# Hybrid layer: windowed pooling, forget-gated causal attention, gated output projections

A Trainium2 kernel in raw Bass, and a series of changes to it. Each change is traced through the code, then its result is given.

The kernel projects a normalised input in jobs of four 128-column weight chunks: four pooling groups, eight attention head pairs, the output projections and a closing embedding gate. Float32 operands are split into a high and a low part, and the tensor engine sums three products into the two halves of `pj`, which the scalar and vector engines empty. During `attend` the pieces of the next job's projection are spread over 19 steps as filler between score tiles, transposes and value products, following `PLAN` or, for the last pair, `PLAN_LATE`. Weights pass through two slots: `raw_in` counts loads, `w_hi_done` and `w_lo_done` count the split parts, `pj_ready` counts finished halves and `pj_free` emptied ones. The output halves are squared and summed as they are emptied, then normalised by `root` and `inverse`, scaled, split again and fed to the gate.

## The inputs

The reference program's inputs, by name, type and shape:

~~~text
x: float32 [1, 1024, 1024]
p: float32 [1, 1, 1024, 256]
norm_pre: float32 [1, 1024]
norm_post: float32 [1, 1024]
w_in: float32 [1, 1024, 6160]
b_f: float32 [1, 16]
w_pool: float32 [1, 4, 256, 256]
pool_scale: float32 [1, 1024]
w_out: float32 [1, 2048, 1024]
w_pg: float32 [1, 1024, 1024]
w_pe: float32 [1, 256, 1024]
~~~

## The kernel

This version passes the check below. Parts that the changes do not touch are left out, as marked.

~~~python
from contextlib import ExitStack
import concourse.bass as bass
from concourse import mybir
F32 = mybir.dt.float32
F32R = mybir.dt.float32r
BF16 = mybir.dt.bfloat16
ACT = mybir.ActivationFunctionType
ALU = mybir.AluOpType
P = 128
D = 1024
S = 1024
KB = D // P
TB = S // P
HALF = 512
HEADS = 16
DH = 64
PAIRS = HEADS // 2
WINDOWS = (2, 4, 8, 16)
GROUPS = len(WINDOWS)
PAD = max(WINDOWS)
PLE = 256
PB = PLE // P
EPS = 1e-6
SCALE = DH ** -0.5
MASKED = -1e30
COL_Q, COL_K, COL_V, COL_Z = 0, D, 2 * D, 3 * D
COL_F = 4 * D
COL_U = COL_F + HEADS
COL_ZP = COL_U + D
JOB_PAIR = GROUPS
JOB_OUT_POOL = JOB_PAIR + PAIRS
JOB_OUT_ATTN = JOB_OUT_POOL + KB // 4
JOB_PG = JOB_OUT_ATTN + KB // 4
def first_half(job):
    return 2 + 8 * job
TILES = 2 * TB
STEPS = TILES + 3
QUADS = {}
# ... lines 39 to 41 left out
NQUADS = 2 + len(QUADS)
PLAN = [2, 2, 2, 1, 1, 1, 2, 2, 2, 2, 1, 2, 1, 1, 2, 2, 2, 2, 2]
PLAN_LATE = [1, 2, 2, 2, 1, 1, 2, 2, 2, 2, 1, 2, 1, 1, 2, 2, 2, 2, 2]
for _plan in (PLAN, PLAN_LATE):
    assert len(_plan) == STEPS and sum(_plan) == 4 * 2 * (KB // 2)
def quad_first(n):
    return (n - 2, 1) in QUADS
def pieces(plan, n):
    at = sum(plan[:n])
    return [(i // 8, i // 4 % 2, 2 * (i % 4)) for i in range(at, at + plan[n])]
FIRST_UNITS = ((0, 0), (1, 0), (0, 1), (1, 1))
def mix_blocks(n):
    at = 4 * (n + 1)
    return [divmod(i, KB) for i in range(at, min(at + 4, 2 * KB))]
def quad_blocks(n, q):
    return range(4 * q, min(4 * q + 4, n % TB + 1))
def hymba_kernel(nc, x, p, norm_pre, norm_post, w_in, b_f, w_pool, pool_scale, w_out, w_pg, w_pe, ramp, out):
    with ExitStack() as ctx:
        def sem(name):
            return ctx.enter_context(nc.semaphore(name))
        def psum(name, shape):
            return ctx.enter_context(nc.psum_tensor(name, shape, F32))
# ... lines 64 to 73 left out
        def sb(name, shape, dt=F32):
            t, place[0] = at(name, shape, dt, place[0])
            return t
# ... lines 77 to 86 left out
        mask_b = sb("mask_b", [P, P], BF16)
        ones = sb("ones", [P, P])
        gpost = sb("gpost", [P, KB])
        pscale = sb("pscale", [P, KB])
        ramp_sb = sb("ramp_sb", [P, GROUPS, PAD])
        bf_sb = sb("bf_sb", [HEADS, 1])
        ssq = sb("ssq", [P, TB])
        rms = sb("rms", [P, TB])
        rinv = sb("rinv", [P, TB])
        eps_sb = sb("eps_sb", [P, 1])
        wait_sb = sb("wait_sb", [P, 1])
        wait_act = sb("wait_act", [P, 1])
        wait_pool = sb("wait_pool", [P, 2])
        neg_max = sb("neg_max", [P, 3])
        den = sb("den", [P, 3])
        rden = sb("rden", [P, 3])
        pv_tmp = sb("pv_tmp", [P, 2, 2 * P])
        pe_raw = sb("pe_raw", [P, 2, PB, P])
        pe_h = sb("pe_h", [P, 2, PB, P], F32R)
        pe_l = sb("pe_l", [P, 2, PB, P], F32R)
        region = place[0]
        q_st, k_st = [], []
        for i in range(2):
            q_st.append(sb(f"q_st{i}", [P, 2, S], F32R))
            k_st.append(sb(f"k_st{i}", [P, 2, S], F32R))
# ... lines 112 to 139 left out
        mix_dram = nc.dram_tensor("mix_scratch", [2 * KB, P, S], F32).ap()
        c8_dram = nc.dram_tensor("c8_scratch", [HEADS, S], F32).ap()
# ... lines 142 to 227 left out
        def f32(t):
            return t.bitcast(F32)
        def half(h):
            return slice(h * HALF, (h + 1) * HALF)
        def chunk_col(job, c, pool):
            if pool:
                return job * 256 + ((COL_U if c < 2 else COL_ZP) + P * (c % 2))
            return job * P + (COL_Z, COL_Q, COL_K, COL_V)[c]
        block = ctx.enter_context(nc.Block())
        @block.sync
        def _(sp):
            def load_w(slot, src, split):
                if split is not None:
                    sp.wait_ge(w_lo_done, split)
                sp.dma_start(w_raw[:, slot], src.rearrange("(k p) c -> p k c", p=P)).then_inc(raw_in[slot], 16)
            def load_in(job, c, pool):
                m = (job if pool else job + GROUPS) * 4 + (1 + c)
                split = m - 1 if pool else None if c == 1 else m if c == 0 else m - 1
                load_w((1 + c) % 2, w_in[0, :, bass.ds(chunk_col(job, c, pool), P)], split)
            def load_out(j):
                rows = slice(D, 2 * D) if j < KB else slice(0, D)
                load_w((1 + j) % 2, w_out[0, rows, (j % KB) * P:(j % KB + 1) * P], 4 * JOB_OUT_POOL + j)
            def load_pg(db, par):
                load_w((1 + par) % 2, w_pg[0, :, bass.ds(db * P, P)], db + 4 * JOB_PG)
# ... lines 252 to 263 left out
            def load_wp(g):
                sp.dma_start(wp_raw, w_pool[0, bass.ds(g, 1)].rearrange("g (c p) n -> p (g c) n", p=P)).then_inc(wp_in, 16)
# ... lines 266 to 292 left out
            def load_cb(pair, hd):
                sp.dma_start(cb[:, hd], c8_dram[bass.ds(pair * 2 + hd, 1), :].broadcast_to([P, S]))\
                  .then_inc(cb_in[hd], 16)
# ... lines 296 to 337 left out
            def load_p(i):
                sp.dma_start(p_raw[:], p[0, 0, i * HALF:(i + 1) * HALF].rearrange("(b t) c -> t b c", t=P)).then_inc(p_in, 16)
            def load_pe(db, par):
                sp.dma_start(pe_raw[:, par], w_pe[0, :, bass.ds(db * P, P)].rearrange("(k p) c -> p k c", p=P))\
                  .then_inc(pe_in[par], 16)
# ... lines 343 to 346 left out
            for i in range(TB):
                sp.wait_ge(pj_ready, first_half(JOB_OUT_ATTN) + 2 * i)
                sp.dma_start(x_raw[:, i % 2], x[0, i * P:(i + 1) * P]).then_inc(xr_in[i % 2], 16)
                if i == 0:
# ... lines 351 to 358 left out
            def store_out(u, db, h, b):
                sp.wait_ge(ost_done, u + 1)
                sp.dma_start(out[0, half(h), bass.ds(db * P, P)].rearrange("(b t) c -> t b c", t=P),
                             gate[:, 1, half(b)].rearrange("p (b c) -> p b c", c=P)).then_inc(out_stored[b], 16)
            def gate_loads(db, par):
                load_pg(db + 2, par)
                sp.wait_ge(pe_lo, db + 1)
                load_pe(db + 2, par)
# ... lines 367 to 380 left out
        def _(pe):
            def three(bank, a_h, a_l, b_h, b_l, start, stop, done=None):
                pe.matmul(bank, a_h, b_h, start=start, stop=False)
                pe.matmul(bank, a_h, b_l, start=False, stop=False)
                last = pe.matmul(bank, a_l, b_h, start=False, stop=stop)
                if done is not None:
                    last.then_inc(done, 1)
            def project_f(h, k0, k1):
                for k in range(k0, k1):
                    three(pj[0:HEADS, h], w_h[:, 0, k, 0:HEADS], w_l[:, 0, k, 0:HEADS], hn_h[:, k, half(h)],
                          hn_l[:, k, half(h)], k == 0, k == KB - 1, pj_ready if k == KB - 1 else None)
            def project(slot, h, k0, k1, moving):
                m_h, m_l = moving
                for k in range(k0, k1):
                    three(pj[:, h], w_h[:, slot, k], w_l[:, slot, k], m_h[:, k, half(h)], m_l[:, k, half(h)],
                          k == 0, k == KB - 1, pj_ready if k == KB - 1 else None)
            def piece(job, c, h, k0, k1, moving=(hn_h, hn_l)):
                if k0 == 0:
                    if h == 0:
                        pe.wait_ge(w_lo_done, job * 4 + (c + 2))
                    pe.wait_ge(pj_free, job * 8 + (2 * c + h + 1))
                project((1 + c) % 2, h, k0, k1, moving)
            def transpose_quad(dst, blocks):
                for n, b in enumerate(blocks):
                    last = pe.transpose(dst[:, n, :], b, ident[:])
                return last
# ... lines 407 to 416 left out
            for i in range(TB):
                turn_x(i)
                if i > TB // 2:
                    if i == TB // 2 + 1:
                        pe.wait_ge(w_lo_done, 1)
                        pe.wait_ge(xt_lo, TB)
                    k = 2 * (i - TB // 2 - 1)
# ... lines 424 to 427 left out
            def linear(g):
                pe.wait_ge(pooled, g * 2 + 2)
                pe.wait_ge(wp_lo, g + 1)
                for dc in range(2):
                    for h in range(2):
                        for c in range(2):
                            three(ps_bank[:, 2 * dc + h], wp_h[:, c, dc * P:(dc + 1) * P], wp_l[:, c, dc * P:(dc + 1) * P],
                                  pooled_h[:, c, half(h)], pooled_l[:, c, half(h)], c == 0, c == 1, lin_ready if c else None)
            def job(j):
                for c in range(4):
                    for h in range(2):
                        piece(j, c, h, 0, KB)
# ... lines 440 to 446 left out
            def scores(pair, par, n):
                hd, i = divmod(n, TB)
                t = slice(i * P, (i + 1) * P)
                if i == 0:
                    pe.wait_ge(ksw_in[hd], pair * 32 + 32)
                if n >= 2:
                    pe.wait_ge(s_shifted, pair * TILES + (n - 1))
                width = (i + 1) * P
                for c0 in range(0, width, HALF):
                    c1 = min(c0 + HALF, width)
                    diagonal = c1 == width
                    pe.matmul(ps[:, n % 2, c0:c1], q_st[par][:, hd, t], k_st[par][:, hd, c0:c1], start=True, stop=False)
                    pe.matmul(ps[:, n % 2, c0:c1], q_st[par][:, hd, t], k_sw[:, hd, c0:c1], start=False, stop=not diagonal)
                    if diagonal:
                        pe.matmul(ps[:, n % 2, c1 - P:c1], ident_b[:], mask_b[:], start=False, stop=True)\
                          .then_inc(s_ready, 1)
            def turn(pair, n, q):
                at_ = pair * NQUADS + QUADS[(n, q)]
                pe.wait_ge(p_ready, pair * TILES + (n + 1))
                pe.wait_ge(t_lo, at_)
                transpose_quad(pt, [e_sb[:, n % 3, b * P:(b + 1) * P] for b in quad_blocks(n, q)]).then_inc(t_ready, 1)
            def turn_v(pair, q):
                if q == 0:
                    pe.wait_ge(pj_free, pair * 8 + (2 + 8 * GROUPS + 8))
                else:
                    pe.wait_ge(t_lo, pair * NQUADS + q)
                transpose_quad(pt, [vT[:, b * P:(b + 1) * P] for b in range(4 * q, 4 * q + 4)]).then_inc(t_ready, 1)
            def values(pair, G):
                hd, g = divmod(G, TB // 2)
                last_quad = QUADS[(2 * G + 1, 1 if 2 * g + 1 >= 4 else 0)]
                pe.wait_ge(t_lo, pair * NQUADS + (last_quad + 1))
                if G >= 1:
                    pe.wait_ge(pv_added, pair * 8 + G)
                top = 2 * g + 1
                for b in range(top + 1):
                    c0 = P if b == top else 0
                    pe.matmul(pv[:, G % 2, c0:], v_s[:, b, hd], pt_h[G % 2][:, b, c0:], start=(b == 0), stop=False)
                    last = pe.matmul(pv[:, G % 2, c0:], v_s[:, b, hd], pt_l[G % 2][:, b, c0:], start=False, stop=(b == top))
                last.then_inc(pv_ready, 1)
            def attend(pair, par, plan, last=False):
                for n in range(STEPS):
                    fill = [(c, h, k, k + 2) for c, h, k in pieces(plan, n)]
                    if quad_first(n):
                        ahead = 2 if n % 2 else 3
                        fill = [(c, h, k, k + 1) for c, h, k0, k1 in fill for k in (k0, k0 + 1)]
                    def filler():
                        if fill:
                            c, h, k0, k1 = fill.pop(0)
                            if last and c == 0:
                                pe.wait_ge(mix_lo_even, h * (KB // 2) + k0 // 2 + 1)
                                pe.wait_ge(mix_lo_odd, h * (KB // 2) + k0 // 2 + 1)
                            piece(pair + (JOB_PAIR + 1), c, h, k0, k1)
                    if quad_first(n):
                        turn(pair, n - 2, 0)
                    if n < TILES:
                        if n == 0:
                            pe.wait_ge(pj_free, pair * 8 + (first_half(JOB_PAIR) + 6))
                        scores(pair, par, n)
                    if 3 <= n < TILES + 2 and not quad_first(n):
                        turn(pair, n - 2, 0)
                    for _ in range(ahead if quad_first(n) else 2 if n == 0 else 1):
                        filler()
                    if n < 2:
                        turn_v(pair, n)
                    elif n == 2:
                        turn(pair, 0, 0)
                    elif quad_first(n):
                        turn(pair, n - 2, 1)
                    elif n == STEPS - 1:
                        values(pair, (n - 4) // 2)
                    while fill:
                        filler()
                    if n >= 4 and n % 2 == 0 and n < STEPS - 1:
                        values(pair, (n - 4) // 2)
# ... lines 521 to 539 left out
            def sum_squares(h):
                pe.wait_ge(sq_summed, 2 * KB - 1 + h)
                for i in range(4 * h, 4 * h + 4):
                    last = pe.matmul(pj[:, h, i:i + 1], gate[:, 1, i * P:(i + 1) * P], ones[:, 0:1], start=True, stop=True)
                last.then_inc(ssum_ready, 1)
            def spread(h):
                pe.wait_ge(diag_done, h + 1)
                pe.matmul((pt[:], pv_bank)[h].rearrange("p b t -> p (b t)"), ones[:], gate[:, 0, half(h)], start=True, stop=True)\
                  .then_inc(rr_spread, 1)
# ... lines 549 to 565 left out
            piece(JOB_PG - 1, 3, 1, KB - 1, KB, attn)
            def embed(db, par, h, done=None):
                bank = ps_bank[:, 2 * par + h]
                if h == 0:
# ... lines 570 to 577 left out
            sum_squares(1)
            def gate_half(slot, h, b, first=False, done=None, k0=0, k1=KB):
                for k in range(k0, k1):
                    if first:
# ... lines 582 to 590 left out
            for u, (db, h) in enumerate(FIRST_UNITS):
                if u < 2:
                    pe.wait_ge(w_lo_done, 4 * JOB_PG + 2 + db)
                else:
                    pe.wait_ge(sig_done, u - 1)
# ... lines 596 to 603 left out
            with pe.Fori(1, KB // 2) as a:
                for par in range(2):
                    for h in range(2):
                        u = a * 4 + (2 * par + h)
                        if h == 0:
                            pe.wait_ge(w_lo_done, a * 2 + (4 * JOB_PG + 2 + par))
                        pe.wait_ge(sig_done, u - 1)
                        gate_half((1 + par) % 2, h, h)
# ... lines 612 to 617 left out
        def _(act):
            def split_hi(slot, loads):
                act.wait_ge(raw_in[slot], loads * 16)
                act.activation(w_h[:, slot], w_raw[:, slot], ACT.Copy).then_inc(w_hi_done, 1)
            def split_next(job, c):
                act.wait_ge(pj_ready, job * 8 + (2 * c + 2))
                split_hi(c % 2, job * 2 + (c // 2 + 2))
            def x_quads(i):
# ... lines 626 to 632 left out
            for i in range(TB):
# ... lines 634 to 639 left out
                if i == 4:
                    act.wait_ge(raw_in[0], 16)
                    act.activation(w_h[:, 0, :, 0:HEADS], w_raw[:, 0, :, 0:HEADS], ACT.Copy).then_inc(w_hi_done, 1)
            x_quads(TB - 2)
            x_quads(TB - 1)
            split_hi(1, 1)
            act.wait_ge(pj_free, 2)
            act.activation(gate[0:HEADS, 1], gate[0:HEADS, 0], ACT.Abs).then_inc(f_act, 1)
            act.wait_ge(f_act, 1)
            act.activation(gate[0:HEADS, 1], gate[0:HEADS, 1], ACT.Exp, scale=-1.0).then_inc(f_act, 1)
            act.wait_ge(f_act, 2)
            act.activation(gate[0:HEADS, 1], gate[0:HEADS, 1], ACT.Ln, bias=1.0).then_inc(f_act, 1)
            def z_half(job, c, h, dst):
                act.wait_ge(pj_ready, job * 8 + (3 + 2 * c + h))
                act.activation(dst, pj[:, h], ACT.Tanh, scale=0.5).then_inc(z_tanh, 1)
            def pool_job(g, first=False):
# ... lines 656 to 670 left out
            with act.Fori(1, GROUPS) as g:
                pool_job(g)
            def evacuate(pair, par, stored, c, h):
                if c == 0 and h == 0:
                    act.wait_ge(gate_stored[par], stored * 16)
                if c == 0:
                    z_half(pair + JOB_PAIR, c, h, gate[:, par, half(h)])
                elif c < 3:
                    act.wait_ge(pj_ready, pair * 8 + (first_half(JOB_PAIR) + 1 + 2 * c + h))
                    for hd in range(2):
                        rows = slice(DH * hd, DH * hd + DH)
                        act.activation((q_st, k_st)[c - 1][par][rows, hd, half(h)], pj[rows, h], ACT.Copy).then_inc(pj_hi, 1)
            for c in range(4):
                split_next(GROUPS, c)
                for h in range(2):
                    evacuate(0, 0, GROUPS, c, h)
            def quad_hi(pair, n, q):
                act.wait_ge(t_ready, pair * NQUADS + (QUADS[(n, q)] + 1))
                G = n // 2
                if G >= 2 and n % 2 == 0 and q == 0:
                    act.wait_ge(pv_ready, pair * 8 + (G - 1))
                bs = quad_blocks(n, q)
                act.activation(pt_h[G % 2][:, bs[0]:bs[-1] + 1, (n % 2) * P:(n % 2 + 1) * P], pt[:, 0:len(bs)], ACT.Copy)\
                   .then_inc(t_hi, 1)
# ... lines 695 to 703 left out
            def v_copy(pair, G):
                hd = G // 4
                act.wait_ge(pv_ready, pair * 8 + (G + 1))
                if G >= 2:
                    act.wait_ge(attn_gated, pair * 8 + (G - 1))
                act.activation(pv_tmp[DH * hd:DH * hd + DH, G % 2], pv[DH * (1 - hd):DH * (1 - hd) + DH, G % 2], ACT.Copy)\
                   .then_inc(pv_copied, 1)
            def mix_high_pool(y, h):
                act.wait_ge(mix_in[h][y], 16)
                act.activation(hn_h[:, y, half(h)], hn_l_raw[:, y, half(h)], ACT.Copy).then_inc(mix_hi, 1)
            def mix_high_attn(y):
# ... lines 715 to 717 left out
                else:
                    act.wait_ge(mix_in[0][y], 32)
                    act.activation(at_h[:, y], at_l_raw[:, y], ACT.Copy).then_inc(mix_hi, 1)
            def out_copy_pool(c, h, job):
                act.wait_ge(pj_ready, first_half(job) + 2 * c + h + 1)
                act.activation(mixed[:, 4 * (job - JOB_OUT_POOL) + c, half(h)], pj[:, h], ACT.Copy).then_inc(pj_free, 1)
            def attend(pair, nxt, par, stored, plan, last=False):
                def finished(n):
                    for c, h, k0 in pieces(plan, n) if n >= 0 else []:
                        if k0 == KB - 2:
                            if last:
                                out_copy_pool(c, h, JOB_OUT_POOL)
                            else:
                                evacuate(nxt, 1 - par, stored, c, h)
                for n in range(STEPS):
                    fill = pieces(plan, n)
                    if 3 <= n < TILES + 2:
                        quad_hi(pair, n - 2, 0)
                    if n >= 5 and n % 2:
                        v_copy(pair, (n - 5) // 2)
                    finished(n - 1)
                    if quad_first(n):
                        quad_hi(pair, n - 2, 1)
                    if n < TILES:
                        exps(pair, n)
                    if n < 2:
                        v_hi(pair, n)
                    elif n == 2:
                        quad_hi(pair, 0, 0)
                    for h, y in mix_blocks(n) if last else []:
                        mix_high_pool(y, h)
                    for c, h, k0 in fill:
                        if (h, k0) == (0, 0):
                            split_next(pair + (JOB_PAIR + 1), c)
                v_copy(pair, (STEPS - 5) // 2)
                finished(STEPS - 1)
            with act.Fori(0, 3) as a:
                attend(a * 2, a * 2 + 1, 0, a + GROUPS, PLAN)
                attend(a * 2 + 1, a * 2 + 2, 1, a + (GROUPS + 1), PLAN)
            attend(PAIRS - 2, PAIRS - 1, 0, 3 + GROUPS, PLAN)
            for h, y in mix_blocks(-1):
                mix_high_pool(y, h)
            attend(PAIRS - 1, None, 1, None, PLAN_LATE, True)
            for c in range(4):
                split_next(JOB_OUT_POOL + 1, c)
                for y in range(3 * c, min(3 * c + 3, KB)):
                    mix_high_attn(y)
                for h in range(2):
                    out_copy_pool(c, h, JOB_OUT_POOL + 1)
            def turned_again(a, c):
                for q in range(2):
                    act.wait_ge(xr_t, a * 8 + (2 * c + q + 1))
                    act.activation(xT[:, 4 * q:4 * q + 4, bass.ds(a * HALF + c * P, P)],
                                   ps_bank[:, 2 * (c % 2) + q].rearrange("p (b t) -> p b t", t=P), ACT.Copy)\
                       .then_inc(xr_done, 1)
                if c in (1, 2):
# ... lines 774 to 776 left out
            def split_pg(par, loads):
                split_hi((1 + par) % 2, loads)
            def pe_part(par, loads):
                act.wait_ge(pe_in[par], loads * 16)
                act.activation(pe_h[:, par], pe_raw[:, par], ACT.Copy).then_inc(pe_hi, 1)
# ... lines 782 to 787 left out
            def root(h):
                act.wait_ge(ssum_ready, h + 1)
                act.activation(rms[:, 4 * h:4 * h + 4], pj[:, h, 4 * h:4 * h + 4], ACT.Sqrt, bias=eps_sb[:], scale=1.0 / D)\
                   .then_inc(rr_done, 1)
            act.activation(wait_act[:], eps_sb[:], ACT.Sqrt)
            root(0)
            def h_high(n):
                h, k = divmod(n, KB)
                act.wait_ge(h_added, n + 1)
                act.activation(at_h[:, k, half(h)], mixed[:, k, half(h)], ACT.Copy).then_inc(h_hi, 1)
# ... lines 798 to 800 left out
                    act.wait_ge(oT_t, u - 1)
                act.activation(gate[:, 0, half(b)], pj[:, b], ACT.Sigmoid).then_inc(sig_done, 1)
            def out_copy(u, b, first=False):
                act.wait_ge(oT_t, u + 1)
                if not first:
                    act.wait_ge(out_stored[b], u * 8 - 8 * b)
                act.activation(gate[:, 1, half(b)].rearrange("p (b c) -> p b c", c=P), (pt[:], pv_bank)[b], ACT.Copy)\
                   .then_inc(ost_done, 1)
            for n in range(2 * KB):
                if n == 1:
                    act.wait_ge(pj_ready, first_half(JOB_PG))
                    split_pg(1, 2 * JOB_PG + 2)
                if n == 4:
                    root(1)
                h_high(n)
                if n == 8:
                    sigmoid(0, 0, True)
                if n == 12:
                    sigmoid(1, 1, True)
            sigmoid(2, 0)
            split_pg(0, 2 * JOB_PG + 2)
            pe_part(0, 2)
            out_copy(0, 0, True)
            sigmoid(3, 1)
            split_pg(1, 2 * JOB_PG + 3)
# ... lines 826 to 843 left out
        def _(pool):
            pool.memset(ident[:], 0.0).then_inc(consts, 1)
            pool.memset(ident_b[:], 0.0).then_inc(consts, 1)
            pool.memset(mask_b[:], 0.0).then_inc(consts, 1)
            pool.memset(ones[:], 1.0).then_inc(consts, 1)
            pool.wait_ge(consts, 4)
            for t in (ident, ident_b):
# ... lines 851 to 854 left out
            def lo(slot, m):
                pool.wait_ge(w_hi_done, m + 1)
                pool.tensor_tensor(w_l[:, slot], w_raw[:, slot], f32(w_h[:, slot]), ALU.subtract).then_inc(w_lo_done, 1)
            pool.wait_ge(g_in, 16)
            for i in range(1, TB, 2):
                pool.wait_ge(x_in[i], 16)
                pool.tensor_tensor(xg[:, i // 2], x_all[:, i], g_pre, ALU.mult).then_inc(xg_done, 1)
                if i == 5:
                    pool.wait_ge(w_hi_done, 1)
                    f_cols = (slice(None), 0, slice(None), slice(0, HEADS))
                    pool.tensor_tensor(w_l[f_cols], w_raw[f_cols], f32(w_h[f_cols]), ALU.subtract).then_inc(w_lo_done, 1)
            lo(1, 1)
            def job_lo(j, c):
                lo(c % 2, j * 4 + (c + 2))
            def pool_job(g):
                job_lo(g, 0)
                pool.wait_ge(wp_hi, g + 1)
                pool.tensor_tensor(wp_l, wp_raw, f32(wp_h), ALU.subtract).then_inc(wp_lo, 1)
                for c in range(1, 4):
                    job_lo(g, c)
            with pool.Fori(0, GROUPS) as g:
                pool_job(g)
            def swap_k(par, hd):
                pool.dma_start(k_sw[DH:P, hd], k_st[par][0:DH, hd]).then_inc(ksw_in[hd], 16)
                pool.dma_start(k_sw[0:DH, hd], k_st[par][DH:P, hd]).then_inc(ksw_in[hd], 16)
            def pair_weights(pair, par):
                for c in range(4):
                    job_lo(pair + (JOB_PAIR + 1), c)
                pool.wait_ge(pj_free, pair * 8 + (first_half(JOB_PAIR + 1) + 6))
                pool.wait_ge(s_ready, pair * TILES + TB)
                pool.tensor_tensor(wait_pool[:, 0:1], ones[:, 0:1], ones[:, 0:1], ALU.subtract)
                swap_k(1 - par, 0)
                pool.wait_ge(s_ready, pair * TILES + TILES)
                pool.tensor_tensor(wait_pool[:, 1:2], ones[:, 0:1], ones[:, 0:1], ALU.subtract)
                swap_k(1 - par, 1)
            for c in range(4):
                job_lo(JOB_PAIR, c)
            pool.wait_ge(pj_free, first_half(JOB_PAIR) + 6)
            swap_k(0, 0)
            swap_k(0, 1)
            with pool.Fori(0, 3) as a:
                pair_weights(a * 2, 0)
                pair_weights(a * 2 + 1, 1)
            pair_weights(PAIRS - 2, 0)
            def mix_low_attn(y):
                pool.wait_ge(mix_hi, 2 * KB + y + 1)
                pool.tensor_tensor(at_l[:, y], at_l_raw[:, y], f32(at_h[:, y]), ALU.subtract).then_inc(mix_lo_even, 1)
            for h in range(2):
                for y in range(0, KB, 2):
                    pool.wait_ge(mix_hi, KB * h + y + 1)
                    pool.tensor_tensor(hn_l[:, y, half(h)], hn_l_raw[:, y, half(h)], f32(hn_h[:, y, half(h)]), ALU.subtract)\
                        .then_inc(mix_lo_even, 1)
            for c in range(4):
                job_lo(JOB_OUT_POOL, c)
            for c in range(4):
                job_lo(JOB_OUT_POOL + 1, c)
                for y in range(3 * c, min(3 * c + 3, KB)):
                    if y % 2 == 0:
                        mix_low_attn(y)
            def pe_low(par, db):
                pool.wait_ge(pe_hi, db + 1)
                pool.tensor_tensor(pe_l[:, par], pe_raw[:, par], f32(pe_h[:, par]), ALU.subtract).then_inc(pe_lo, 1)
            pe_low(0, 0)
            pe_low(1, 1)
            with pool.Fori(JOB_OUT_ATTN, JOB_PG) as j:
                for c in range(4):
# ... lines 921 to 932 left out
        def _(dve):
            def x_quads(i):
                for q in range(2):
# ... lines 936 to 938 left out
                    dve.tensor_tensor(hn_l[:, 4 * q:4 * q + 4, cols], ps_bank[:, r % 4].rearrange("p (b t) -> p b t", t=P),
                                      f32(hn_h[:, 4 * q:4 * q + 4, cols]), ALU.subtract).then_inc(xt_lo, 1)
            dve.memset(eps_sb[:], EPS).then_inc(eps_set, 1)
            for i in range(TB):
# ... lines 943 to 959 left out
            for h in range(2):
                dve.wait_ge(pj_ready, h + 1)
                if h == 0:
                    dve.wait_ge(ssq_done, TB)
                dve.tensor_scalar(gate[0:HEADS, 0, half(h)], pj[0:HEADS, h], bf_sb[:], -1.0, ALU.add, ALU.mult)\
                   .then_inc(pj_free, 1)
            dve.memset(e_sb[:, 1, 0:PAD], 0.0).then_inc(f_steps, 1)
            dve.wait_ge(f_act, 3)
# ... lines 968 to 975 left out
            def z_half(dst, h, index):
                dve.wait_ge(z_tanh, index + 1)
                dve.scalar_tensor_tensor(out=dst, in0=dst, scalar=1.0, in1=pj[:, h], op0=ALU.add, op1=ALU.mult)\
                   .then_inc(pj_free, 1)
            def gate_linear(g):
                dve.wait_ge(pj_free, 8 * g + 10)
                if g == 0:
                    dve.wait_ge(pscale_half, 1)
                for dc in range(2):
                    for h in range(2):
                        n = 4 * g + 2 * dc + h
                        dve.wait_ge(lin_ready, n + 1)
                        dve.scalar_tensor_tensor(out=gate[:, dc, half(h)], in0=ps_bank[:, 2 * dc + h],
                                                 scalar=pscale[:, 2 * g + dc:2 * g + dc + 1], in1=gate[:, dc, half(h)],
                                                 op0=ALU.mult, op1=ALU.mult).then_inc(lin_gated, 1)
            steps = [0]
            def then(ins):
                ins.then_inc(pool_steps, 1)
                steps[0] += 1
            def pool_window(g, c):
                w = WINDOWS[g]
                u, sums, win = e_sb[:, 0, 0:S], e_sb[:, 1], e_sb[:, 2, 0:S]
                dve.wait_ge(pj_free, 8 * g + 4 + 2 * c)
                if (g, c) == (0, 0):
                    dve.wait_ge(f_steps, 1)
                then(dve.tensor_tensor_scan(sums[:, PAD:], ones[:, 0:1].broadcast_to([P, S]), u, 0.0, ALU.mult, ALU.add))
                dve.wait_ge(pool_steps, steps[0])
                then(dve.tensor_tensor(win, sums[:, PAD:], sums[:, PAD - w:PAD - w + S], ALU.subtract))
                dve.wait_ge(pool_steps, steps[0])
                then(dve.tensor_tensor(win[:, 0:PAD], win[:, 0:PAD], ramp_sb[:, g], ALU.mult))
                dve.wait_ge(pool_steps, steps[0])
                then(dve.scalar_tensor_tensor(out=win, in0=win, scalar=1.0 / w, in1=u, op0=ALU.mult, op1=ALU.subtract))
                dve.wait_ge(pool_steps, steps[0])
                if g > 0:
                    dve.wait_ge(lin_ready, 4 * g)
                then(dve.tensor_copy(pooled_h[:, c], win))
                dve.wait_ge(pool_steps, steps[0])
                dve.tensor_tensor(pooled_l[:, c], win, f32(pooled_h[:, c]), ALU.subtract).then_inc(pooled, 1)
            for g in range(GROUPS):
                if g:
                    gate_linear(g - 1)
                for c in range(4):
                    for h in range(2):
                        if c < 2:
                            dve.wait_ge(pj_ready, 8 * g + 3 + 2 * c + h)
                            dve.tensor_copy(e_sb[:, 0, half(h)], pj[:, h]).then_inc(pj_free, 1)
                        else:
                            z_half(gate[:, c - 2, half(h)], h, 4 * g + 2 * (c - 2) + h)
                    if c < 2:
                        pool_window(g, c)
            gate_linear(GROUPS - 1)
            def evacuate(pair, par, c, h):
                if c == 0:
                    z_half(gate[:, par, half(h)], h, pair * 2 + (4 * GROUPS + h))
                elif c < 3:
                    st = (q_st, k_st)[c - 1][par]
                    for hd in range(2):
                        rows, other = slice(DH * hd, DH * hd + DH), slice(DH * (1 - hd), DH * (1 - hd) + DH)
                        dve.wait_ge(pj_hi, pair * 8 + (4 * c + 2 * h + hd - 3))
                        low = dve.tensor_tensor(st[other, hd, half(h)], pj[rows, h], f32(st[rows, hd, half(h)]), ALU.subtract)
                    low.then_inc(pj_free, 1)
                else:
                    dve.wait_ge(pj_ready, pair * 8 + (8 * GROUPS + 9 + h))
                    dve.tensor_copy(vT[:, half(h)], pj[:, h]).then_inc(pj_free, 1)
            dve.wait_ge(c8_stored, 16)
            for c in range(4):
                for h in range(2):
                    evacuate(0, 0, c, h)
            def wait_scores(pair, n):
                if n % TB == 0:
                    dve.wait_ge(cb_in[n // TB], pair * 16 + 16)
                dve.wait_ge(s_ready, pair * TILES + (n + 1))
                dve.memset(wait_sb[:], 0.0)
# ... lines 1049 to 1059 left out
            def quad_lo(pair, n, q):
                G, bs = n // 2, quad_blocks(n, q)
                at_ = (slice(None), slice(bs[0], bs[-1] + 1), slice((n % 2) * P, (n % 2 + 1) * P))
                dve.wait_ge(t_hi, pair * NQUADS + (QUADS[(n, q)] + 1))
                dve.tensor_tensor(pt_l[G % 2][at_], pt[:, 0:len(bs)], f32(pt_h[G % 2][at_]), ALU.subtract)\
                   .then_inc(t_lo, 1)
            def v_lo(pair, q):
                dve.wait_ge(t_hi, pair * NQUADS + (q + 1))
                dve.tensor_tensor(v_s[:, 4 * q:4 * q + 4, :, DH:P], pt[:].rearrange("p b (h d) -> p b h d", h=2),
                                  f32(v_s[:, 4 * q:4 * q + 4, :, 0:DH]), ALU.subtract).then_inc(t_lo, 1)
            def add_and_gate(pair, par, G):
                hd = G // 4
                rows = slice(DH * hd, DH * hd + DH)
                cols = slice((G % 4) * 2 * P, (G % 4 + 1) * 2 * P)
                dve.wait_ge(pv_copied, pair * 8 + (G + 1))
                dve.tensor_tensor(pv_tmp[rows, G % 2], pv[rows, G % 2], pv_tmp[rows, G % 2], ALU.add).then_inc(pv_added, 1)
                dve.wait_ge(pv_added, pair * 8 + (G + 1))
                dve.tensor_tensor(gate[rows, par, cols], gate[rows, par, cols], pv_tmp[rows, G % 2], ALU.mult)\
                   .then_inc(attn_gated, 1)
            def mix_low_pool(y, h):
                dve.wait_ge(mix_hi, KB * h + y + 1)
                dve.tensor_tensor(hn_l[:, y, half(h)], hn_l_raw[:, y, half(h)], f32(hn_h[:, y, half(h)]), ALU.subtract)\
                   .then_inc(mix_lo_odd, 1)
            def mix_low_attn(y):
                dve.wait_ge(mix_hi, 2 * KB + y + 1)
                src = gate[:, 1] if y == KB - 1 else at_l_raw[:, y]
                dve.tensor_tensor(at_l[:, y], src, f32(at_h[:, y]), ALU.subtract).then_inc(mix_lo_odd, 1)
            def attend(pair, nxt, par, plan, last=False):
                def finished(n):
                    done = [(c, h) for c, h, k0 in pieces(plan, n) if k0 == KB - 2] if n >= 0 and not last else []
                    for c, h in done:
                        evacuate(nxt, 1 - par, c, h)
                    return done
                for n in range(STEPS):
                    if quad_first(n):
                        quad_lo(pair, n - 2, 0)
                    if n < TILES:
                        wait_scores(pair, n)
                        shift(pair, n)
                    if 3 <= n < TILES + 2 and not quad_first(n):
                        quad_lo(pair, n - 2, 0)
                    turn = n >= 5 and n % 2
                    if not finished(n - 1) and turn:
                        add_and_gate(pair, par, (n - 5) // 2)
                        turn = False
                    if quad_first(n):
                        quad_lo(pair, n - 2, 1)
                    if n < TILES:
                        normalise(pair, n)
                    if n < 2:
                        v_lo(pair, n)
                    elif n == 2:
                        quad_lo(pair, 0, 0)
                    if turn:
                        add_and_gate(pair, par, (n - 5) // 2)
                    for h, y in mix_blocks(n) if last else []:
                        if y % 2:
                            mix_low_pool(y, h)
                add_and_gate(pair, par, (STEPS - 5) // 2)
                finished(STEPS - 1)
# ... lines 1120 to 1131 left out
            dve.wait_ge(sum_zeroed, 1)
            dve.wait_ge(pj_free, first_half(JOB_OUT_ATTN))
            def p_low(c, a):
                dve.wait_ge(p_hi, a * 2 + c)
# ... lines 1136 to 1139 left out
            def out_half(a, c, h):
                n = a * 8 + (2 * c + h)
                m = mixed[:, bass.ds(a * 4 + c, 1), half(h)].rearrange("p a s -> p (a s)")
                dve.wait_ge(pj_ready, n + (first_half(JOB_OUT_ATTN) + 1))
                dve.tensor_tensor(m, pj[:, h], m, ALU.add).then_inc(pj_free, 1)
                dve.wait_ge(pj_free, n + (first_half(JOB_OUT_ATTN) + 1))
                dve.tensor_tensor(vT[:, half(h)], m, m, ALU.mult).then_inc(squared, 1)
                dve.wait_ge(squared, n + 1)
                dve.tensor_tensor(gate[:, 1, half(h)], gate[:, 1, half(h)], vT[:, half(h)], ALU.add)\
                   .then_inc(sq_summed, 1)
# ... lines 1150 to 1160 left out
            def inverse(h):
                dve.wait_ge(rr_done, h + 1)
                dve.reciprocal(rinv[:, 4 * h:4 * h + 4], rms[:, 4 * h:4 * h + 4]).then_inc(rr_inv, 1)
                dve.wait_ge(rr_inv, h + 1)
                for i in range(4 * h, 4 * h + 4):
                    last = dve.tensor_scalar(gate[:, 0, i * P:(i + 1) * P], ident[:], rinv[:, i:i + 1], None, ALU.mult)
                last.then_inc(diag_done, 1)
            def scale(n):
                h, k = divmod(n, KB)
                if k == 0:
                    dve.wait_ge(rr_spread, h + 1)
                dve.scalar_tensor_tensor(out=mixed[:, k, half(h)], in0=mixed[:, k, half(h)], scalar=gpost[:, k:k + 1],
                                         in1=(pt[:], pv_bank)[h].rearrange("p b t -> p (b t)"),
                                         op0=ALU.mult, op1=ALU.mult).then_inc(h_scaled, 1)
            def h_low(n):
                h, k = divmod(n, KB)
                dve.wait_ge(h_hi, n + 1)
                dve.tensor_tensor(at_l[:, k, half(h)], mixed[:, k, half(h)], f32(at_h[:, k, half(h)]), ALU.subtract)\
                   .then_inc(h_lo, 1)
            inverse(0)
            for n in range(2 * KB + 2):
                if n < 2 * KB:
                    scale(n)
                if n >= 2:
                    h_low(n - 2)
                if n == 2:
                    out_half(KB // 4 - 1, 3, 1)
                if n == 5:
                    inverse(1)
            def finish(u, db, par, h, b):
                g = gate[:, 0, half(b)]
                dve.wait_ge(sig_done, u + 1)
                dve.tensor_tensor(g, ps_bank[:, 2 * par + h], g, ALU.mult).then_inc(gp_mul, 1)
                dve.wait_ge(gp_mul, u + 1)
                dve.tensor_tensor(g, g, mixed[:, bass.ds(db, 1), half(h)].rearrange("p a s -> p (a s)"), ALU.add)\
                   .then_inc(oT_done, 1)
            for u, (db, h) in enumerate(FIRST_UNITS):
                finish(u, db, db, h, u % 2)
            with dve.Fori(1, KB // 2) as a:
                for par in range(2):
                    for h in range(2):
                        finish(a * 4 + (2 * par + h), a * 2 + par, par, h, h)
_INS = ["x", "p", "norm_pre", "norm_post", "w_in", "b_f", "w_pool", "pool_scale", "w_out", "w_pg", "w_pe"]
def kernel(**inputs):
# ... lines 1205 to 1210 left out
    for name in _INS:
        a = np.ascontiguousarray(inputs[name])
        arrays[f"in_{name}"] = a
        args.append(nc.dram_tensor(f"in_{name}", a.shape, mb.dt.from_np(a.dtype), kind="ExternalInput").ap())
# ... lines 1215 to 1218 left out
    args.append(nc.dram_tensor("in_ramp", ramp.shape, mb.dt.float32, kind="ExternalInput").ap())
    args.append(nc.dram_tensor("out_0", (1, 1024, 1024), mb.dt.float32, kind="ExternalOutput").ap())
# ... lines 1221 to 1224 left out
~~~

## The check

Each version is built for the chip and then run in the instruction-level simulator with its race detector on. The run must end, and the outputs must be finite and agree with the reference within bounds. A version can fail by a data race (a PSUM bank conflict among them), a semaphore race, a deadlock, NaN or inf, wrong values, a read of memory that it has not written, or a refusal by the build. The simulator fills memory that was never written with NaN and refuses most reads of bytes that still belong to an earlier tile.

## Change 1, to the kernel above

~~~diff
--- before.py
+++ after.py
@@ -485,17 +485,14 @@
                 last.then_inc(pv_ready, 1)
             def attend(pair, par, plan, last=False):
                 for n in range(STEPS):
-                    fill = [(c, h, k, k + 2) for c, h, k in pieces(plan, n)]
-                    if quad_first(n):
-                        ahead = 2 if n % 2 else 3
-                        fill = [(c, h, k, k + 1) for c, h, k0, k1 in fill for k in (k0, k0 + 1)]
+                    fill = pieces(plan, n)
                     def filler():
                         if fill:
-                            c, h, k0, k1 = fill.pop(0)
+                            c, h, k0 = fill.pop(0)
                             if last and c == 0:
                                 pe.wait_ge(mix_lo_even, h * (KB // 2) + k0 // 2 + 1)
                                 pe.wait_ge(mix_lo_odd, h * (KB // 2) + k0 // 2 + 1)
-                            piece(pair + (JOB_PAIR + 1), c, h, k0, k1)
+                            piece(pair + (JOB_PAIR + 1), c, h, k0, k0 + 2)
                     if quad_first(n):
                         turn(pair, n - 2, 0)
                     if n < TILES:
@@ -504,7 +501,8 @@
                         scores(pair, par, n)
                     if 3 <= n < TILES + 2 and not quad_first(n):
                         turn(pair, n - 2, 0)
-                    for _ in range(ahead if quad_first(n) else 2 if n == 0 else 1):
+                    filler()
+                    if n == 0:
                         filler()
                     if n < 2:
                         turn_v(pair, n)
@@ -746,9 +744,6 @@
                         quad_hi(pair, 0, 0)
                     for h, y in mix_blocks(n) if last else []:
                         mix_high_pool(y, h)
-                    for c, h, k0 in fill:
-                        if (h, k0) == (0, 0):
-                            split_next(pair + (JOB_PAIR + 1), c)
                 v_copy(pair, (STEPS - 5) // 2)
                 finished(STEPS - 1)
             with act.Fori(0, 3) as a:
@@ -810,7 +805,7 @@
                 if n == 1:
                     act.wait_ge(pj_ready, first_half(JOB_PG))
                     split_pg(1, 2 * JOB_PG + 2)
-                if n == 4:
+                if n == 5:
                     root(1)
                 h_high(n)
                 if n == 8:
@@ -877,9 +872,14 @@
             def swap_k(par, hd):
                 pool.dma_start(k_sw[DH:P, hd], k_st[par][0:DH, hd]).then_inc(ksw_in[hd], 16)
                 pool.dma_start(k_sw[0:DH, hd], k_st[par][DH:P, hd]).then_inc(ksw_in[hd], 16)
+            def job_split(job, c):
+                pool.wait_ge(pj_ready, job * 8 + (2 * c + 2))
+                pool.wait_ge(raw_in[c % 2], job * 32 + (16 * (c // 2) + 32))
+                pool.tensor_copy(w_h[:, c % 2], w_raw[:, c % 2]).then_inc(w_hi_done, 1)
+                job_lo(job, c)
             def pair_weights(pair, par):
                 for c in range(4):
-                    job_lo(pair + (JOB_PAIR + 1), c)
+                    job_split(pair + (JOB_PAIR + 1), c)
                 pool.wait_ge(pj_free, pair * 8 + (first_half(JOB_PAIR + 1) + 6))
                 pool.wait_ge(s_ready, pair * TILES + TB)
                 pool.tensor_tensor(wait_pool[:, 0:1], ones[:, 0:1], ones[:, 0:1], ALU.subtract)
@@ -905,7 +905,7 @@
                     pool.tensor_tensor(hn_l[:, y, half(h)], hn_l_raw[:, y, half(h)], f32(hn_h[:, y, half(h)]), ALU.subtract)\
                         .then_inc(mix_lo_even, 1)
             for c in range(4):
-                job_lo(JOB_OUT_POOL, c)
+                job_split(JOB_OUT_POOL, c)
             for c in range(4):
                 job_lo(JOB_OUT_POOL + 1, c)
                 for y in range(3 * c, min(3 * c + 3, KB)):
@@ -1024,16 +1024,17 @@
                     if c < 2:
                         pool_window(g, c)
             gate_linear(GROUPS - 1)
-            def evacuate(pair, par, c, h):
+            def evacuate(pair, par, c, h, heads=(0, 1)):
                 if c == 0:
                     z_half(gate[:, par, half(h)], h, pair * 2 + (4 * GROUPS + h))
                 elif c < 3:
                     st = (q_st, k_st)[c - 1][par]
-                    for hd in range(2):
+                    for hd in heads:
                         rows, other = slice(DH * hd, DH * hd + DH), slice(DH * (1 - hd), DH * (1 - hd) + DH)
                         dve.wait_ge(pj_hi, pair * 8 + (4 * c + 2 * h + hd - 3))
                         low = dve.tensor_tensor(st[other, hd, half(h)], pj[rows, h], f32(st[rows, hd, half(h)]), ALU.subtract)
-                    low.then_inc(pj_free, 1)
+                    if 1 in heads:
+                        low.then_inc(pj_free, 1)
                 else:
                     dve.wait_ge(pj_ready, pair * 8 + (8 * GROUPS + 9 + h))
                     dve.tensor_copy(vT[:, half(h)], pj[:, h]).then_inc(pj_free, 1)
@@ -1086,10 +1087,7 @@
                 dve.tensor_tensor(at_l[:, y], src, f32(at_h[:, y]), ALU.subtract).then_inc(mix_lo_odd, 1)
             def attend(pair, nxt, par, plan, last=False):
                 def finished(n):
-                    done = [(c, h) for c, h, k0 in pieces(plan, n) if k0 == KB - 2] if n >= 0 and not last else []
-                    for c, h in done:
-                        evacuate(nxt, 1 - par, c, h)
-                    return done
+                    return [(c, h) for c, h, k0 in pieces(plan, n) if k0 == KB - 2] if n >= 0 and not last else []
                 for n in range(STEPS):
                     if quad_first(n):
                         quad_lo(pair, n - 2, 0)
@@ -1099,6 +1097,8 @@
                     if 3 <= n < TILES + 2 and not quad_first(n):
                         quad_lo(pair, n - 2, 0)
                     turn = n >= 5 and n % 2
+                    for c, h in finished(n - 1):
+                        evacuate(nxt, 1 - par, c, h, (0,) if c in (1, 2) else (0, 1))
                     if not finished(n - 1) and turn:
                         add_and_gate(pair, par, (n - 5) // 2)
                         turn = False
@@ -1183,9 +1183,9 @@
                     scale(n)
                 if n >= 2:
                     h_low(n - 2)
-                if n == 2:
+                if n == 3:
                     out_half(KB // 4 - 1, 3, 1)
-                if n == 5:
+                if n == 6:
                     inverse(1)
             def finish(u, db, par, h, b):
                 g = gate[:, 0, half(b)]
~~~

The change feeds projection fillers in two-block pieces, moves the pair jobs' high weight split from `split_next` to a Pool `job_split`, gives `evacuate` a `heads` argument, and shifts `root(1)`, `out_half` and `inverse(1)`. Two things are to be checked: whether the increments of `w_hi_done` from two engines stay in job order, and whether `attend` evacuates both heads and raises `pj_free` for every q and k half.

The scalar engine brings `w_hi_done` to 22 by the end of job 4, and Pool's `job_lo(JOB_PAIR, 3)` waits for 22 before `job_split` makes 23. Jobs 5 to 12 stay on Pool. At job 13 the scalar `split_next` waits for `pj_ready` 106, which does not follow Pool's increment to 54, so that handover is unordered. This fault lies eight jobs on and is never met.

For `pj_free`, the f halves give 2, jobs 0 to 4 give 40 and the z halves of job 5 give 2, in all 44. In step 8 the vector engine evacuates the first q half with heads `(0,)`, and `if 1 in heads:` withholds its raise; no call in `attend` passes head 1 for q or k.

In step 9 the second filler is `piece(5, 2, 0, 0, 2)`, which waits for `pj_free` 5 * 8 + 5 = 45. PE stops before step 10. The scalar engine then stops in `quad_hi(pair, 8, 0)` and the vector engine in `wait_scores(pair, 10)`, both waiting for PE's step 10. Neither can raise `pj_free`, so the circle is closed.

Verdict: it deadlocks.

Result: the version deadlocked.

~~~text
DeadlockException: Deadlock detected!
simulate(): machine quiescent with 20 timeline(s) still parked — deadlock:
  Core 0: PE waits for ACT, ACT waits for PE.
  The program has branches, so an instruction said to be still to come may never run.
  Core 0: PE is stuck at I-1730 (Matmult, kernel.py:383): pj_free (Sem159) is 44 and must be >= 45. ACT I-5712 (Activation,
~~~

## Change 2, to the kernel above

~~~diff
--- before.py
+++ after.py
@@ -96,7 +96,7 @@
         eps_sb = sb("eps_sb", [P, 1])
         wait_sb = sb("wait_sb", [P, 1])
         wait_act = sb("wait_act", [P, 1])
-        wait_pool = sb("wait_pool", [P, 2])
+        wait_pool = sb("wait_pool", [P, 3])
         neg_max = sb("neg_max", [P, 3])
         den = sb("den", [P, 3])
         rden = sb("rden", [P, 3])
@@ -485,17 +485,14 @@
                 last.then_inc(pv_ready, 1)
             def attend(pair, par, plan, last=False):
                 for n in range(STEPS):
-                    fill = [(c, h, k, k + 2) for c, h, k in pieces(plan, n)]
-                    if quad_first(n):
-                        ahead = 2 if n % 2 else 3
-                        fill = [(c, h, k, k + 1) for c, h, k0, k1 in fill for k in (k0, k0 + 1)]
+                    fill = pieces(plan, n)
                     def filler():
                         if fill:
-                            c, h, k0, k1 = fill.pop(0)
+                            c, h, k0 = fill.pop(0)
                             if last and c == 0:
                                 pe.wait_ge(mix_lo_even, h * (KB // 2) + k0 // 2 + 1)
                                 pe.wait_ge(mix_lo_odd, h * (KB // 2) + k0 // 2 + 1)
-                            piece(pair + (JOB_PAIR + 1), c, h, k0, k1)
+                            piece(pair + (JOB_PAIR + 1), c, h, k0, k0 + 2)
                     if quad_first(n):
                         turn(pair, n - 2, 0)
                     if n < TILES:
@@ -504,7 +501,8 @@
                         scores(pair, par, n)
                     if 3 <= n < TILES + 2 and not quad_first(n):
                         turn(pair, n - 2, 0)
-                    for _ in range(ahead if quad_first(n) else 2 if n == 0 else 1):
+                    filler()
+                    if n == 0:
                         filler()
                     if n < 2:
                         turn_v(pair, n)
@@ -810,7 +808,7 @@
                 if n == 1:
                     act.wait_ge(pj_ready, first_half(JOB_PG))
                     split_pg(1, 2 * JOB_PG + 2)
-                if n == 4:
+                if n == 5:
                     root(1)
                 h_high(n)
                 if n == 8:
@@ -1183,9 +1181,9 @@
                     scale(n)
                 if n >= 2:
                     h_low(n - 2)
-                if n == 2:
+                if n == 3:
                     out_half(KB // 4 - 1, 3, 1)
-                if n == 5:
+                if n == 6:
                     inverse(1)
             def finish(u, db, par, h, b):
                 g = gate[:, 0, half(b)]
~~~

The change issues projection fillers in two-block pieces, one per slot, moves `root(1)`, `out_half(KB // 4 - 1, 3, 1)` and `inverse(1)` one step later, and widens `wait_pool` to three columns. Two things are to be checked: whether the fillers around `turn` still issue every piece of `pj` in plan order, and whether `ssum_ready` and `rr_done` can be reached from the new positions among `h_high` and `h_low`.

`PLAN` and `PLAN_LATE` each sum to 32 pieces, and `fill.pop(0)` takes them in index order. Each step calls `filler()` once, step 0 twice, and `while fill:` empties the list. At two blocks a piece that is 64 blocks, eight for each of eight halves. A half starting at piece i waits for `pj_free` of the half that ended at piece i - 5. With two pieces a step at most, that lies two or more steps back, and `finished(n - 1)` empties it one step later. Plan order holds.

`out_half` at vector step 3 follows `h_low(1)`, which needs `h_hi` 2. `h_high(1)` follows a wait for `pj_ready` 130, met by `piece(JOB_PG - 1, 3, 1, KB - 1, KB, attn)` ahead of `sum_squares(1)`. The `split_pg` between them waits for a load that `load_pg` holds for `w_lo_done` 65, which chunk 3 of job 15 needs as well. `out_half` then makes `sq_summed` 16, and `sum_squares(1)` makes `ssum_ready` 2.

`root(1)` follows `h_high(4)`, whose block `scale(4)` writes in step 4. `inverse(1)` in step 6 follows `h_low(4)`, which needs `h_hi` 5, raised ahead of `root(1)`. None of these waits points forward, so `rr_done` reaches 2.

Verdict: it passes the check.

Result: the version passed the check.

## Change 3, on top of change 2

~~~diff
--- before.py
+++ after.py
@@ -744,9 +744,6 @@
                         quad_hi(pair, 0, 0)
                     for h, y in mix_blocks(n) if last else []:
                         mix_high_pool(y, h)
-                    for c, h, k0 in fill:
-                        if (h, k0) == (0, 0):
-                            split_next(pair + (JOB_PAIR + 1), c)
                 v_copy(pair, (STEPS - 5) // 2)
                 finished(STEPS - 1)
             with act.Fori(0, 3) as a:
@@ -756,6 +753,7 @@
             for h, y in mix_blocks(-1):
                 mix_high_pool(y, h)
             attend(PAIRS - 1, None, 1, None, PLAN_LATE, True)
+            act.wait_ge(w_lo_done, 4 * (JOB_OUT_POOL + 1) + 2)
             for c in range(4):
                 split_next(JOB_OUT_POOL + 1, c)
                 for y in range(3 * c, min(3 * c + 3, KB)):
@@ -875,9 +873,15 @@
             def swap_k(par, hd):
                 pool.dma_start(k_sw[DH:P, hd], k_st[par][0:DH, hd]).then_inc(ksw_in[hd], 16)
                 pool.dma_start(k_sw[0:DH, hd], k_st[par][DH:P, hd]).then_inc(ksw_in[hd], 16)
+            def job_split(job, c):
+                pool.wait_ge(pj_ready, job * 8 + (2 * c + 2))
+                pool.wait_ge(raw_in[c % 2], job * 32 + (16 * (c // 2) + 32))
+                pool.tensor_tensor(wait_pool[:, 2:3], ones[:, 0:1], ones[:, 0:1], ALU.subtract)
+                pool.tensor_copy(w_h[:, c % 2], w_raw[:, c % 2]).then_inc(w_hi_done, 1)
+                job_lo(job, c)
             def pair_weights(pair, par):
                 for c in range(4):
-                    job_lo(pair + (JOB_PAIR + 1), c)
+                    job_split(pair + (JOB_PAIR + 1), c)
                 pool.wait_ge(pj_free, pair * 8 + (first_half(JOB_PAIR + 1) + 6))
                 pool.wait_ge(s_ready, pair * TILES + TB)
                 pool.tensor_tensor(wait_pool[:, 0:1], ones[:, 0:1], ones[:, 0:1], ALU.subtract)
@@ -903,7 +907,7 @@
                     pool.tensor_tensor(hn_l[:, y, half(h)], hn_l_raw[:, y, half(h)], f32(hn_h[:, y, half(h)]), ALU.subtract)\
                         .then_inc(mix_lo_even, 1)
             for c in range(4):
-                job_lo(JOB_OUT_POOL, c)
+                job_split(JOB_OUT_POOL, c)
             for c in range(4):
                 job_lo(JOB_OUT_POOL + 1, c)
                 for y in range(3 * c, min(3 * c + 3, KB)):
~~~

The change moves the high weight split inside `attend` from `split_next` to a Pool `job_split`, and adds a wait on `w_lo_done` before the `split_next(JOB_OUT_POOL + 1, c)` loop. Two things are to be checked: whether `job_split` writes `w_h` only after its load has landed and its readers are done, and whether `w_hi_done` counts in chunk order where the splitting passes between the two engines.

`job_split` waits for `pj_ready` `job * 8 + (2 * c + 2)`, the count after both halves of chunk c - 1, the last readers of slot `c % 2`. The Trainium skill's TensorE page states that matmuls complete in program order, so those reads are over. Its `raw_in` wait, `job * 32 + (16 * (c // 2) + 32)`, is 16 for each load of the slot, the same count as in `split_next`. The DMA page of the Trainium skill says that the full count means all data landed. The subtraction in `lo` waits for `w_hi_done` m + 1, which the copy raises.

`w_hi_done` stands at 22 after job 4. Pool's `job_lo(JOB_PAIR, 3)` waits for 22, and then Pool alone makes the 32 increments of jobs 5 to 12, up to 54. `lo(1, 53)` raises `w_lo_done` to 54, exactly `4 * (JOB_OUT_POOL + 1) + 2`. After that wait the scalar engine makes 55. Pool's last split needs `pj_ready` 104, raised during `attend`, so the new wait is met without a circle.

Verdict: it passes the check.

Result: the version passed the check.

## Change 4, on top of change 2

~~~diff
--- before.py
+++ after.py
@@ -96,7 +96,7 @@
         eps_sb = sb("eps_sb", [P, 1])
         wait_sb = sb("wait_sb", [P, 1])
         wait_act = sb("wait_act", [P, 1])
-        wait_pool = sb("wait_pool", [P, 3])
+        wait_pool = sb("wait_pool", [P, 2])
         neg_max = sb("neg_max", [P, 3])
         den = sb("den", [P, 3])
         rden = sb("rden", [P, 3])
@@ -808,7 +808,7 @@
                 if n == 1:
                     act.wait_ge(pj_ready, first_half(JOB_PG))
                     split_pg(1, 2 * JOB_PG + 2)
-                if n == 5:
+                if n == 4:
                     root(1)
                 h_high(n)
                 if n == 8:
~~~

The change narrows `wait_pool` to two columns and moves `root(1)` from step 5 to step 4 of the `h_high` loop, with `out_half` at step 3 and `inverse(1)` at step 6 unchanged. Two things are to be checked: whether `ssum_ready` can reach its second count without any `h_high` placed after `root(1)`, and whether every access to `wait_pool` lies within two columns.

Ahead of `root(1)` at step 4 the scalar engine runs `h_high(0)` to `h_high(3)`, which bring `h_hi` to 4. On the vector engine `out_half(KB // 4 - 1, 3, 1)` stands in step 3, after `scale(3)` and `h_low(1)`, so it needs `h_hi` 2. `h_high(1)` follows a wait for `pj_ready` 130, and `piece(JOB_PG - 1, 3, 1, KB - 1, KB, attn)` raises that before `sum_squares(1)`. `out_half` is the sixteenth raise of `sq_summed`; `sum_squares(1)` waits for 2 * 8 - 1 + 1 = 16 and makes `ssum_ready` 2. No `h_high` after `root(1)` is part of this chain.

With `root(1)` through, `rr_done` is 2 and `h_high(4)` makes `h_hi` 5. In vector step 6 `h_low(4)` needs that 5, and `inverse(1)` behind it needs `rr_done` 2. Both are supplied.

`pair_weights` writes `wait_pool[:, 0:1]` and `wait_pool[:, 1:2]`. Two columns cover both slices, so each dummy subtraction lands inside the narrowed buffer.

Verdict: it passes the check.

Result: the version passed the check.

## Change 5, on top of change 4

~~~diff
--- before.py
+++ after.py
@@ -756,6 +756,7 @@
             for h, y in mix_blocks(-1):
                 mix_high_pool(y, h)
             attend(PAIRS - 1, None, 1, None, PLAN_LATE, True)
+            act.wait_ge(w_lo_done, 4 * (JOB_OUT_POOL + 1) + 2)
             for c in range(4):
                 split_next(JOB_OUT_POOL + 1, c)
                 for y in range(3 * c, min(3 * c + 3, KB)):
@@ -808,7 +809,7 @@
                 if n == 1:
                     act.wait_ge(pj_ready, first_half(JOB_PG))
                     split_pg(1, 2 * JOB_PG + 2)
-                if n == 4:
+                if n == 5:
                     root(1)
                 h_high(n)
                 if n == 8:
~~~

The change adds a scalar-engine wait on `w_lo_done` before the `split_next(JOB_OUT_POOL + 1, c)` loop and moves `root(1)` to step 5 of the `h_high` loop. Two things are to be checked: whether `w_lo_done` can reach the awaited count using only splits issued before that wait, and whether `inverse(1)` gets `rr_done` without `root(1)` depending on later vector-engine work.

Each `lo(slot, m)` waits for `w_hi_done` m + 1 and raises `w_lo_done` to m + 1. The awaited `4 * (JOB_OUT_POOL + 1) + 2` is 54, so it needs m = 53, which is `job_lo(JOB_OUT_POOL, 3)`. Its high part is `split_next(12, 3)`, issued inside the last `attend`: `PLAN_LATE` hands out 24 pieces by step 14, so piece 24, `(3, 0, 0)`, falls in step 15. That split needs `pj_ready` 104, the end of chunk 2 of job 12. Pool's even pool-mix blocks ahead of that `job_lo` need `mix_hi` 15, and `mix_blocks` supplies 16 by step 2. All of this precedes the wait, which is met; the next split is m = 54.

In the closing loops `root(1)` at step 5 follows `h_high(4)`, whose block `scale(4)` writes in vector step 4. Its `ssum_ready` 2 comes from `sq_summed` 16, completed by `out_half` in vector step 3. `inverse(1)` in step 6 follows `h_low(4)`, needing `h_hi` 5, already raised. `root(1)` needs nothing from vector step 6 or later, so `rr_done` reaches 2.

Verdict: it passes the check.

Result: the version passed the check.
